# A change to a kernel

A Trainium2 kernel in raw Bass. Each change is traced through the code before it is run; then its result is given, and at the end why.

## The inputs

From the reference program:

~~~python
D_MODEL = 2048
BATCH = 1
SEQ = 256
DEPTH = 1
MEM_LEN = 256
HEAD_DIM = 128
DIFF_HEADS = 8
DIFF_HALF = HEAD_DIM // 2
DIFF_WIDTH = DIFF_HEADS * HEAD_DIM
MOBA_HEADS = 8
MOBA_WIDTH = MOBA_HEADS * HEAD_DIM
D_MIX = DIFF_WIDTH + MOBA_WIDTH
IN_COLS = 3 * DIFF_WIDTH + 3 * MOBA_WIDTH + D_MIX
MOBA_BLOCK = 256
MOBA_TOPK = 3
MOBA_Q_CHUNK = 32
DENSE_Q_BLOCK = 128
MEM_HEADS = 4
MEM_WIDTH = MEM_HEADS * HEAD_DIM
EPS = 1e-6
SPLITS = [DIFF_WIDTH, 2 * DIFF_WIDTH, 3 * DIFF_WIDTH,
          3 * DIFF_WIDTH + MOBA_WIDTH, 3 * DIFF_WIDTH + 2 * MOBA_WIDTH,
          3 * DIFF_WIDTH + 3 * MOBA_WIDTH]
kernel_name = "hybrid_diffattn_moba_gated_memxattn"
_drawn_inputs = setup_inputs
def setup_inputs(seed: int = 0) -> dict:
    key = jax.random.key(seed)
    ks = jax.random.split(key, 16)
    f32 = jnp.float32
    def w(k, shape, fan_in):
        return jax.random.normal(k, shape, f32) * fan_in ** -0.5
    def gain(k, shape):
        return 1.0 + 0.02 * jax.random.normal(k, shape, f32)
    return {
        "x": jax.random.normal(ks[0], (BATCH, SEQ, D_MODEL), f32),
        "mem": jax.random.normal(ks[1], (BATCH, MEM_LEN, D_MODEL), f32),
        "norm_mix_g": gain(ks[2], (DEPTH, D_MODEL)),
        "w_in": w(ks[3], (DEPTH, D_MODEL, IN_COLS), D_MODEL),
        "lambda_q1": 0.1 * jax.random.normal(ks[4], (DEPTH, DIFF_HALF), f32),
        "lambda_k1": 0.1 * jax.random.normal(ks[5], (DEPTH, DIFF_HALF), f32),
        "lambda_q2": 0.1 * jax.random.normal(ks[6], (DEPTH, DIFF_HALF), f32),
        "lambda_k2": 0.1 * jax.random.normal(ks[7], (DEPTH, DIFF_HALF), f32),
        "subln_g": gain(ks[8], (DEPTH, HEAD_DIM)),
        "w_out": w(ks[9], (DEPTH, D_MIX, D_MODEL), D_MIX),
        "norm_mem_g": gain(ks[10], (DEPTH, D_MODEL)),
        "mem_norm_g": gain(ks[11], (DEPTH, D_MODEL)),
        "w_q_mem": w(ks[12], (DEPTH, D_MODEL, MEM_WIDTH), D_MODEL),
        "w_kv_mem": w(ks[13], (DEPTH, D_MODEL, 2 * MEM_WIDTH), D_MODEL),
        "w_o_mem": w(ks[14], (DEPTH, MEM_WIDTH, D_MODEL), MEM_WIDTH),
        "final_g": gain(ks[15], (D_MODEL,)),
    }
def setup_inputs(seed=0):
    import zlib
    import numpy as np
    out = dict(_drawn_inputs(seed))
    spreads = {}
    factors = {'norm_mix_g': 4.109,
     'lambda_k1': 5.593,
     'lambda_q2': 5.852,
     'subln_g': 8.0,
     'norm_mem_g': 8.0,
     'mem_norm_g': 8.0,
     'final_g': 2.744}
    for name, (base, spread) in spreads.items():
        noise = np.random.default_rng([zlib.crc32(name.encode()), seed]).standard_normal(out[name].shape)
        drawn = base * np.exp(spread * noise) if base else spread * noise
        out[name] = __import__('jax').numpy.asarray(drawn.astype(out[name].dtype))
    for name, factor in factors.items():
        out[name] = (out[name] * factor).astype(out[name].dtype)
    return out
~~~

## The kernel

This version passes the check below. Parts that the changes do not touch are left out, as marked.

~~~python
from contextlib import ExitStack
import concourse.bass as bass
from concourse import mybir
F32 = mybir.dt.float32
F32R = mybir.dt.float32r
I32 = mybir.dt.int32
ACT = mybir.ActivationFunctionType
ALU = mybir.AluOpType
AX = mybir.AxisListType
P = 128
SEQ = 256
DM = 2048
NT = SEQ // P
KO = DM // P
COLS = 512
GK = 4
NG = KO // GK
HEADS = 8
PAIRS = 2 * HEADS // 2
KIND_PAIRS = HEADS // 2
HALF_D = P // 2
PAIR_HALVES = 4 * NG
SPLITS = 4
RAW = 8
EPS = 1e-6
LAM_INIT = 0.2
# ... lines 27 to 33 stand in the diff
    def __init__(self, name, maps, scale, first_pair):
        self.name, self.maps, self.scale, self.first_pair = name, maps, scale, first_pair
        self.diff = maps == 2
DIFF = Kind("diff", 2, DIFF_SCALE, 0)
MOBA = Kind("moba", 1, HEAD_SCALE, KIND_PAIRS)
TAIL = ([("out", 0, g) for g in range(3)] + [("out", 1, g) for g in range(3)]
# ... lines 40 to 43 left out
WO_HALF0 = 2 * len(TAIL)
TAIL_GROUP0 = PAIRS * 2 * NG
TAIL_HALF0 = 2 * TAIL_GROUP0
STREAM = [(what, n, g, hf) for what, n, g in TAIL for hf in range(2)] + [
    ("wo", n, 0, hf) for n in range(4) for hf in range(2)]
BLOCKS = ([("x", 0, 4), ("x", 1, 6), ("x", 2, 4), ("x", 3, 6)]
# ... lines 50 to 56 stand in the diff
def wait(engine, semaphore, value):
    if isinstance(value, int) and value <= 0:
        return
    engine.wait_ge(semaphore, value)
def program(nc, x, mem, norm_mix_g, w_in, lambda_q1, lambda_k1, lambda_q2, lambda_k2,
            subln_g, w_out, norm_mem_g, mem_norm_g, w_q_mem, w_kv_mem, w_o_mem, final_g, out):
    with ExitStack() as ctx:
        def sbuf(name, shape, dtype=F32):
            return ctx.enter_context(nc.sbuf_tensor(name, shape, dtype))
        def sem(name):
            return ctx.enter_context(nc.semaphore(name))
        w_raw = sbuf("w_raw", [P, RAW, GK // 2, COLS])
        w_hi = sbuf("w_hi", [P, SPLITS, GK // 2, COLS], F32R)
        w_lo = sbuf("w_lo", [P, SPLITS, GK // 2, COLS], F32R)
# ... lines 71 to 74 left out
        cT_hi = sbuf("cT_hi", [P, GK, SEQ], F32R)
        cT_lo = sbuf("cT_lo", [P, GK, SEQ], F32R)
        xs = sbuf("xs", [P, NT, DM])
# ... lines 78 to 87 left out
        ident = sbuf("ident", [P, P])
        dist = sbuf("dist", [P, SEQ])
        slopes = sbuf("slopes", [P, 2 * HEADS])
        mix_gain = sbuf("mix_gain", [KO, P])
        gains = sbuf("gains", [2 * KO + 1, P])
        gainsT = sbuf("gainsT", [P, 3 * KO + 1])
        small = sbuf("small", [P, 160])
        wo_hi = yT_hi[:, :, :].rearrange("p k s -> p (k s)").rearrange("p (h k n) -> p h k n", k=GK // 2, n=COLS)
        wo_lo = yT_lo[:, :, :].rearrange("p k s -> p (k s)").rearrange("p (h k n) -> p h k n", k=GK // 2, n=COLS)
# ... lines 97 to 108 left out
        qk_sb, at = carve(pool, 0, NT, COLS)
        gate_sb, at = carve(pool, at, NT, 2 * P)
        sig_sb, at = carve(pool, at, NT, 2 * P)
        prob_sb, at = carve(pool, at, 2, 2, SEQ + P)
        y_sb, at = carve(pool, at, NT, 2 * P)
        junk, at = carve(pool, at, COLS)
        assert at <= 9 * COLS
        junk_row, _ = carve(pool, 0, DM)
        lam_in, _ = carve(pool, DM, 4, HALF_D)
        lam_prod, _ = carve(pool, DM + 4 * HALF_D, 2, HALF_D)
        qm_sb, at = carve(pool, 0, NT, COLS)
        km_sb, at = carve(pool, at, NT, COLS)
        o_sb, vm_sb = qm_sb, km_sb
        qmT_sb, at = carve(pool, at, 4, SEQ)
        kmT_sb, at = carve(pool, at, 4, SEQ)
        assert at <= 8 * COLS
        mem_flat = mems[:, :, :].rearrange("p t d -> p (t d)")
        pm_sb, at = carve(mem_flat, 0, NT, 4, SEQ)
        pmT_sb, at = carve(mem_flat, at, NT, 2, 4, P)
        result = mems
        def columns(start, *shape):
            return carve(small, start, *shape)
        x_sq, at = columns(0, NT)
        x_ms, at = columns(at, NT)
        r_x, at = columns(at, NT)
        neg_r_x, at = columns(at, NT)
        newton, at = columns(at, 4)
        neg_max, at = columns(at, 2, 2, 2)
        exp_sum, at = columns(at, 2, 2, 2)
        inv_sum1, at = columns(at, 2, 2)
        mix, at = columns(at, 2, 2)
        inv_sum0, at = columns(at, 2, 2)
        inv_sq, at = columns(at, 2, 2)
        o_sq, at = columns(at, 2, 2)
        o_ms, at = columns(at, 2, 2)
        r_o, at = columns(at, 2, 2)
        y_scale, at = columns(at, 2, 2)
        lam_dot, at = columns(at, 2)
        lam_exp, at = columns(at, 2)
        neg_lam, at = columns(at, 1)
        mem_sq4, at = columns(at, NT, 4)
        mem_sq, at = columns(at, NT)
        sub_gain, at = columns(at, 1)
        warm, at = columns(at, 1)
        x1_tot, at = columns(at, NT)
        x2_tot, at = columns(at, NT)
        mem_ms, at = columns(at, NT)
        r_mem, at = columns(at, NT)
        x1_sq, at = columns(at, NT, 4)
        x1_ms, at = columns(at, NT)
        r_x1, at = columns(at, NT)
        q_scale, at = columns(at, NT)
# ... lines 161 to 172 stand in the diff
        warm_ready = sem("warm_ready")
# ... lines 174 to 179 stand in the diff
        ident_ready = sem("ident_ready")
        consts_ready = sem("consts_ready")
        gainsT_made = sem("gainsT_made")
# ... lines 183 to 238 left out
        om_made = sem("om_made")
        om_ready = sem("om_ready")
        omT_made = sem("omT_made")
        omT_hi_ready = sem("omT_hi_ready")
        omT_ready = sem("omT_ready")
        wo_done = sem("wo_done")
        x2_ready = sem("x2_ready")
        x2_summed = sem("x2_summed")
        x2_gained = sem("x2_gained")
        r_x2_steps = sem("r_x2_steps")
        r_x2_ready = sem("r_x2_ready")
        out_ready = [sem("out_ready_dve"), sem("out_ready_act")]
        out_stored = sem("out_stored")
# ... lines 252 to 258 left out
        x_tiles = x[0].rearrange("(t p) d -> p t d", p=P)
        mem_tiles = mem[0].rearrange("(t p) d -> p t d", p=P)
        out_tiles = out[0].rearrange("(t p) d -> p t d", p=P)
        block = ctx.enter_context(nc.Block())
        @block.sync
        def _(sp):
            SLABS = {("diff", 0): (0, 1), ("diff", 1): (2, 6), ("moba", 0): (3, 4), ("moba", 1): (5, 7)}
            def load_pair_half(kind, pair, local, n):
                wait(sp, lo_made, PAIR_HALVES * pair + n - RAW + 1)
                for part, slab in enumerate(SLABS[kind.name, n // (2 * NG)]):
                    sp.dma_start(w_raw[:, n % RAW, :, part * 2 * P:(part + 1) * 2 * P],
# ... lines 270 to 283 stand in the diff
            with sp.Fori(KIND_PAIRS, PAIRS) as j:
                for n in range(PAIR_HALVES):
                    load_pair_half(MOBA, j, j - KIND_PAIRS, n)
            sp.dma_start(mems[:, :, :], mem_tiles).then_inc(mem_loaded, 16)
            for i, (what, n, g, hf) in enumerate(STREAM):
                first_col = n * COLS + (COLS if what == "vm" else 0)
                sp.wait_ge(lo_made, TAIL_HALF0 + i - RAW + 1)
                for k in range(GK // 2):
                    sp.dma_start(w_raw[:, i % RAW, k], tail_groups[what][2 * g + hf][:, k, first_col:first_col + COLS]
                                 ).then_inc(half_loaded[i % RAW], 16)
            sp.wait_ge(lo_made, TAIL_HALF0 + WO_HALF0 + 2)
# ... lines 295 to 305 stand in the diff
            pool_e.memset(warm, 0.0).then_inc(warm_ready, 1)
            pool_e.iota(dist[:, :], pattern=[[1, SEQ]], base=-P, channel_multiplier=-1,
# ... lines 308 to 317 left out
                                  2.0 ** (-8.0 * (h + 1) / HEADS)).then_inc(consts_ready, 1)
        CONSTS = 2 + 2 * HEADS
# ... lines 320 to 327 stand in the diff
                        pe.matmul(acc, hi[:, k0 + k, tok], w_hi[:, slot, k], start=first and k == 0, stop=False)
                        pe.matmul(acc, hi[:, k0 + k, tok], w_lo[:, slot, k], start=False, stop=False)
                        m = pe.matmul(acc, lo[:, k0 + k, tok], w_hi[:, slot, k], start=False,
                                      stop=last and k == GK // 2 - 1)
                m.then_inc(half_done, 1)
            def transpose_block(b):
# ... lines 334 to 341 stand in the diff
                    pe.wait_ge(x1_ready, NT * (n + 1))
# ... lines 343 to 348 stand in the diff
                            m = pe.transpose(ps[:, bank + i, (k * NT + t) * P:(k * NT + t + 1) * P],
                                             rows_of[:, t, col:col + P], ident[:, :])
                    m.then_inc(block_made, 1)
            def attend(n, a, kind, yT_after):
                x_bank, y_bank = (6, 4), (7, 5)
                if n == 0:
                    for part in range(2):
                        for u in range(2):
                            for t in range(NT):
                                col = (part * 2 + u) * P
# ... lines 359 to 361 left out
                if n in (2, 3):
                    u = n - 2
                    if u == 0:
                        pe.wait_ge(qkT_ready, 2 * a + 2)
                        wait(pe, yT_ready, a)
                    banks = (x_bank[u], y_bank[u])
                    for t in (1, 0):
                        for c in range(kind.maps):
                            part = slice(c * HALF_D, (c + 1) * HALF_D) if kind.diff else slice(0, P)
                            keys = (t + 1) * P
                            col = 0 if t == 1 else SEQ
                            tok = slice(t * P, (t + 1) * P)
                            acc = ps[:, banks[c], col:col + keys]
# ... lines 375 to 385 left out
                if n in (8, 10):
# ... lines 387 to 390 left out
                    head = slice(u * P, (u + 1) * P)
                    for t, i, kt in ((0, 0, 0), (1, 1, 0), (1, 2, 1)):
                        acc = ps[:, y_bank[u], t * P:(t + 1) * P]
# ... lines 394 to 404 left out
            def project_pair(j, kind):
                for n in range(PAIR_HALVES):
                    if n == 0:
                        wait(pe, qk0_ready, j)
                        wait(pe, qk1_ready, j)
                    if n == PAIR_HALVES // 2:
                        if kind is None:
                            pe.wait_ge(gainsT_ready, 3)
                        wait(pe, v_ready, 2 * j)
                    within = n % (2 * NG)
                    if kind is None and n < 2 * NG:
                        pe.wait_ge(block_lo, n + 1)
# ... lines 417 to 424 stand in the diff
            with pe.Fori(0, WARM_UP):
                pe.matmul(ps[:, 2, 0:P], ident[:, :], ident[:, :], start=True, stop=True)
# ... lines 427 to 436 stand in the diff
            with pe.Fori(KIND_PAIRS + 1, PAIRS) as j:
                project_pair(j, MOBA)
# ... lines 439 to 442 left out
            for w, (what, n, g) in enumerate(TAIL):
                if (what, n, g) == ("out", 0, 0):
                    pe.wait_ge(qk0_ready, PAIRS)
                    pe.wait_ge(qk1_ready, PAIRS)
                if (what, n, g) == ("out", 1, 0):
                    pe.wait_ge(v_ready, 2 * PAIRS)
                if (what, n, g) == ("out", 0, 3):
                    pe.wait_ge(yT_ready, PAIRS)
# ... lines 451 to 461 left out
                hi, lo = operand[what]
# ... lines 463 to 494 left out
                if what == "vm" and g >= 2:
                    t = g - 2
                    pe.wait_ge(exp_m_ready, t + 1)
                    for kb in range(2):
                        for h in range(4):
# ... lines 500 to 534 stand in the diff
                act.wait_ge(half_loaded[i % RAW], 32 * (turn + i // RAW + 1))
                raw = w_raw[:, i % RAW]
                if tail and i in range(WO_HALF0, WO_HALF0 + SPLITS):
                    act.activation(wo_hi[:, i - WO_HALF0], raw, ACT.Copy).then_inc(hi_made, 1)
# ... lines 539 to 544 stand in the diff
                first_gain = {"x": 0, "x1": KO, "mem": 2 * KO}[source]
                act.wait_ge(block_made, 2 * b + i + 1)
                for k in (2 * i, 2 * i + 1):
                    into = cT_hi[:, k] if source == "x1" else aT_hi[:, GK * n + k]
                    gain = first_gain + GK * n + k
                    m = act.activation(into, ps[:, bank + i, (k % 2) * SEQ:(k % 2 + 1) * SEQ], ACT.Identity,
                                       scale=gainsT[:, gain:gain + 1])
                m.then_inc(block_hi, 1)
            def chunk_b_out(a, t):
                gate = ps[:, 2 + t, 2 * P:4 * P]
                act.activation(sig_sb[:, t], gate, ACT.Exp, scale=neg_r_x[:, t:t + 1])
                act.activation(gate_sb[:, t], gate, ACT.Identity, scale=r_x[:, t:t + 1]).then_inc(gate_ready, 1)
                act.activation(v_hi[:, t], ps[:, 2 + t, 0:2 * P], ACT.Identity, scale=r_x[:, t:t + 1]
                               ).then_inc(v_hi_ready, 1)
            def attend(n, a, kind):
                x_bank, y_bank = (6, 4), (7, 5)
                if n == 0:
                    act.wait_ge(half_done, PAIR_HALVES * (a + 1))
                    wait(act, y_ready, a)
                    chunk_b_out(a, 0)
                if n == 1:
                    for i, (hi, scale) in enumerate(((qT_hi, kind.scale), (kT_hi, 1.0))):
                        act.wait_ge(qkT_made, 2 * a + i + 1)
                        act.activation(hi[:, :, :].rearrange("p u s -> p (u s)"), ps[:, 4 + i, :], ACT.Copy,
                                       scale=scale).then_inc(qkT_hi_ready, 1)
                if n == 2:
                    chunk_b_out(a, 1)
                if n in (4, 5):
                    u = n - 4
                    act.wait_ge(max_ready, 2 * a + u + 1)
                    for c in range(kind.maps):
                        for t in (1, 0):
                            cols = slice(0, SEQ) if t == 1 else slice(SEQ, SEQ + P)
# ... lines 578 to 581 left out
                if n in (7, 9):
                    u = (n - 7) // 2
                    act.wait_ge(probT_made, 2 * a + u + 1)
                    act.activation(probT_hi[:, u].rearrange("p i q -> p (i q)"), ps[:, x_bank[u], 0:3 * P],
                                   ACT.Copy).then_inc(probT_hi_ready, 1)
# ... lines 587 to 593 left out
            def qk1_out(j):
                act.wait_ge(half_done, PAIR_HALVES * j + PAIR_HALVES // 2)
                act.activation(qk_sb[:, 1], ps[:, 1, :], ACT.Identity, scale=r_x[:, 1:2]).then_inc(qk1_ready, 1)
            def pair_window(j, kind):
                for n in range(PAIR_HALVES):
                    split_hi(PAIR_HALVES * j + n + 2, n + 2, 2 * j)
# ... lines 600 to 628 stand in the diff
                    act.wait_ge(x_summed, n - 5)
                if n == 12:
# ... lines 631 to 640 left out
            for i in range(2 * len(TAIL)):
# ... lines 642 to 672 left out
                if i == 48:
                    act.wait_ge(half_done, done_at("km", 0, 3))
                    act.wait_ge(r_mem_steps, 2 + RSQRT_STEPS)
# ... lines 676 to 687 left out
                    m.then_inc(exp_m_ready, 1)
            for i in range(WO_HALF0 + 2, WO_HALF0 + SPLITS):
# ... lines 690 to 724 stand in the diff
                source, n, bank = BLOCKS[b]
                first_gain = {"x": 0, "x1": KO, "mem": 2 * KO}[source]
                dve.wait_ge(block_hi, 2 * b + i + 1)
                for k in (2 * i, 2 * i + 1):
                    hi, lo = (cT_hi[:, k], cT_lo[:, k]) if source == "x1" else \
                             (aT_hi[:, GK * n + k], aT_lo[:, GK * n + k])
                    gain = first_gain + GK * n + k
                    m = dve.scalar_tensor_tensor(lo, ps[:, bank + i, (k % 2) * SEQ:(k % 2 + 1) * SEQ],
# ... lines 733 to 739 stand in the diff
                    dve.wait_ge(steps, done + 3 * i + 1)
                    dve.scalar_tensor_tensor(scratch, a, -0.5, y, ALU.mult, ALU.mult).then_inc(steps, 1)
                    dve.wait_ge(steps, done + 3 * i + 2)
                    dve.tensor_tensor(scratch, scratch, y, ALU.mult).then_inc(steps, 1)
# ... lines 744 to 751 stand in the diff
                s, gate = sig_sb[:, t, half], gate_sb[:, t, half]
                dve.tensor_scalar(s, s, 1.0, None, ALU.add).then_inc(silu_steps, 1)
# ... lines 754 to 756 left out
                dve.tensor_tensor(gate, gate, s, ALU.mult).then_inc(silu_steps, 1)
            def attend(n, a, kind, y_out_at):
                x_bank, y_bank = (6, 4), (7, 5)
                local = a - kind.first_pair
                if n == 1:
                    for i, (hi, lo, scale) in enumerate(((qT_hi, qT_lo, kind.scale), (kT_hi, kT_lo, 1.0))):
                        flat = "p u s -> p (u s)"
                        dve.wait_ge(qkT_hi_ready, 2 * a + i + 1)
                        dve.scalar_tensor_tensor(lo[:, :, :].rearrange(flat), ps[:, 4 + i, :], scale,
                                                 hi[:, :, :].rearrange(flat).bitcast(F32),
                                                 ALU.mult, ALU.subtract).then_inc(qkT_ready, 1)
                if n in (2, 3):
                    t = n - 2
                    dve.wait_ge(v_hi_ready, 2 * a + t + 1)
                    dve.scalar_tensor_tensor(v_lo[:, t], ps[:, 2 + t, 0:2 * P], r_x[:, t:t + 1],
                                             v_hi[:, t].bitcast(F32), ALU.mult, ALU.subtract).then_inc(v_ready, 1)
# ... lines 773 to 839 left out
                if n == y_out_at:
                    gain = sub_gain[:, 0:1] if kind.diff else 1.0
                    hi = yT_hi[:, bass.ds(2 * a, 2), :]
                    lo = yT_lo[:, bass.ds(2 * a, 2), :]
# ... lines 844 to 849 left out
            def qk0_out(j):
                dve.wait_ge(half_done, PAIR_HALVES * j + PAIR_HALVES // 2)
                dve.tensor_scalar(qk_sb[:, 0], ps[:, 0, :], r_x[:, 0:1], None, ALU.mult).then_inc(qk0_ready, 1)
# ... lines 853 to 858 left out
            def row_rms(sums, ms, r, steps, extra):
                dve.tensor_scalar(ms, sums, 1.0 / DM, EPS, ALU.mult, ALU.add).then_inc(steps, 1)
                dve.wait_ge(steps, extra + 1)
                rsqrt(r, ms, newton[:, 0:NT], steps, extra + 1)
            dve.wait_ge(gainsT_made, 1)
            dve.tensor_copy(gainsT[:, 0:KO], ps[:, 3, 0:KO]).then_inc(gainsT_ready, 1)
            dve.wait_ge(gainsT_ready, 1)
            block_lo_bank(0, 0)
            split_lo(0, 0)
            block_lo_bank(0, 1)
            split_lo(1, 1)
# ... lines 870 to 879 stand in the diff
                    dve.tensor_scalar(sub_gain, gainsT[:, 3 * KO:3 * KO + 1], 1.0 - LAM_INIT, None, ALU.mult
                                      ).then_inc(gainsT_ready, 1)
                if n == 7:
                    dve.wait_ge(x_summed, NT)
                    row_rms(x_sq, x_ms, r_x, r_x_steps, 0)
                    dve.tensor_scalar(neg_r_x, r_x, -1.0, None, ALU.mult).then_inc(r_x_ready, 1)
# ... lines 886 to 896 left out
                if n == 14:
                    dve.wait_ge(lam_exps, 1)
                    dve.tensor_tensor(neg_lam, lam_exp[:, 1:2], lam_exp[:, 0:1], ALU.subtract).then_inc(lam_ready, 1)
# ... lines 900 to 908 left out
            for i in range(2 * len(TAIL)):
# ... lines 910 to 928 left out
                if i == 42:
# ... lines 930 to 933 left out
                    dve.tensor_scalar(q_scale, r_x1, HEAD_SCALE, None, ALU.mult).then_inc(q_scale_ready, 1)
                    dve.wait_ge(q_scale_ready, 1)
                if i == 44:
                    dve.wait_ge(half_done, done_at("qm", 0, 3))
                    dve.tensor_scalar(qm_sb[:, 0], ps[:, 6, :], q_scale[:, 0:1], None, ALU.mult).then_inc(qm_ready, 1)
# ... lines 939 to 941 left out
                if i == 48:
                    dve.wait_ge(half_done, done_at("km", 0, 3))
                    dve.tensor_scalar(km_sb[:, 0], ps[:, 0, :], r_mem[:, 0:1], None, ALU.mult).then_inc(km_ready, 1)
# ... lines 945 to 947 left out
                if i == 52:
                    for t in range(NT):
                        dve.wait_ge(scores_m_made, t + 1)
                        banks = ps[:, (4, 0)[t]:(4, 0)[t] + 2, :].rearrange("p b (h k) -> p (b h) k", k=SEQ)
                        dve.tensor_reduce(neg_max_m[:, t], banks, axis=AX.X, op=ALU.max, negate=True
                                          ).then_inc(max_m_ready, 1)
            for i in range(WO_HALF0 + 2, WO_HALF0 + SPLITS):
# ... lines 955 to 960 stand in the diff
                dve.tensor_copy(pmT_sb[:, t, 1].rearrange("p h q -> p (h q)"), ps[:, (6, 4)[t] + 1, :]
                                ).then_inc(pmT_ready[1], 1)
# ... lines 963 to 1004 stand in the diff
    import numpy as np
    import concourse.bacc as bacc
# ... lines 1007 to 1017 left out
~~~

## The check

Each version is built for the chip and then run in the instruction-level simulator with its race detector on. The run must end, and the outputs must be finite and agree with the reference within bounds. A version can fail by a data race, a semaphore race, a deadlock, NaN or inf, wrong values, a read of memory that it has not written, or a refusal by the build. The simulator fills memory that was never written with NaN and refuses most reads of bytes that still belong to an earlier tile.

## Change 1, to the kernel above

~~~diff
--- before.py
+++ after.py
@@ -27,7 +27,6 @@
 MASKED = -3.0e38
 DIFF_SCALE = float(HALF_D) ** -0.5
 HEAD_SCALE = float(P) ** -0.5
-DVE_COLS = 5 * DM // 8
 RSQRT_SEED = float(0x5F3759DF)
 RSQRT_STEPS = 10
 class Kind:
@@ -50,7 +49,9 @@
           + [("mem", 0, 4), ("mem", 1, 6), ("x1", 0, 4), ("mem", 2, 6), ("mem", 3, 4),
              ("x1", 1, 4), ("x1", 2, 4), ("x1", 3, 4)])
 BLOCK_AFTER = {5: 4, 6: 5, 8: 6, 9: 7, 10: 8, 11: 9, 14: 10, 19: 11}
-WO_BANKS = ((2, 3, 4, 5), (0, 1, 6, 7))
+WO_PIECES = (((0, 512, 2), (512, 512, 3), (1024, 512, 4), (1536, 512, 5)),
+             ((0, 512, 0), (512, 512, 1), (1024, 512, 6), (1536, 256, 7), (1792, 256, 2)))
+X_PARTS = ((0, 256), (256, 512), (512, 1024), (1024, 1536), (1536, 2048))
 WARM_UP = 8
 def done_at(what, n, g):
     return TAIL_HALF0 + 2 * (TAIL.index((what, n, g)) + 1)
@@ -161,12 +162,14 @@
         neg_max_m, at = columns(at, NT, 4)
         sum_m, at = columns(at, NT, 4)
         inv_sum_m, at = columns(at, NT, 4)
-        x2_sq, at = columns(at, NT, 4)
+        x2_sq, at = columns(at, NT, 5)
+        x2_base, at = columns(at, NT)
         x2_ms, at = columns(at, NT)
+        x2_half, at = columns(at, NT)
         r_x2, at = columns(at, NT)
         assert at <= 160
         ps = ctx.enter_context(nc.psum_tensor("ps", [P, 8, COLS], F32))
-        x_loaded = [sem(f"x_loaded{n}") for n in range(4)]
+        x_loaded = [sem(f"x_loaded{n}") for n in range(len(X_PARTS))]
         mem_loaded = sem("mem_loaded")
         mix_gain_loaded = sem("mix_gain_loaded")
         gains_loaded = sem("gains_loaded")
@@ -174,6 +177,8 @@
         lam_loaded = sem("lam_loaded")
         final_g_loaded = sem("final_g_loaded")
         half_loaded = [sem(f"half_loaded{s}") for s in range(RAW)]
+        first_hi = sem("first_hi")
+        first_lo = sem("first_lo")
         hi_made = sem("hi_made")
         lo_made = sem("lo_made")
         half_done = sem("half_done")
@@ -270,14 +275,13 @@
                                  in_slabs[n % (2 * NG)][:, :, slab, bass.ds(2 * P * local, 2 * P)]
                                  ).then_inc(half_loaded[n % RAW], 16)
             def load_x(n):
-                sp.dma_start(xs[:, :, n * COLS:(n + 1) * COLS],
-                             x_tiles[:, :, n * COLS:(n + 1) * COLS]).then_inc(x_loaded[n], 16)
-            sp.dma_start(mix_gain[:, :], norm_mix_g[0].rearrange("(k p) -> k p", p=P)).then_inc(mix_gain_loaded, 16)
+                a, b = X_PARTS[n]
+                sp.dma_start(xs[:, :, a:b], x_tiles[:, :, a:b]).then_inc(x_loaded[n], 16)
             load_x(0)
             for n in range(PAIR_HALVES):
                 load_pair_half(DIFF, 0, 0, n)
-                if n in (0, 2, 4):
-                    load_x(n // 2 + 1)
+                if n in (0, 1, 3, 5):
+                    load_x((n + 1) // 2 + 1)
             with sp.Fori(1, KIND_PAIRS) as j:
                 for n in range(PAIR_HALVES):
                     load_pair_half(DIFF, j, j, n)
@@ -295,11 +299,11 @@
             sp.dma_start(final_gs, final_g.partition_broadcast(P)).then_inc(final_g_loaded, 16)
             sp.wait_ge(out_ready[0], 1)
             sp.dma_start(out_tiles[:, 0, :], result[:, 0, :]).then_inc(out_stored, 16)
-            sp.wait_ge(out_ready[0], 2)
-            sp.dma_start(out_tiles[:, 1, 0:DVE_COLS], result[:, 1, 0:DVE_COLS]).then_inc(out_stored, 16)
-            sp.wait_ge(out_ready[1], 1)
-            sp.dma_start(out_tiles[:, 1, DVE_COLS:DM], result[:, 1, DVE_COLS:DM]).then_inc(out_stored, 16)
-            sp.wait_ge(out_stored, 48)
+            for i, (q, engine) in enumerate(((0, 0), (2, 1), (1, 0), (3, 1))):
+                sp.wait_ge(out_ready[engine], (2, 1, 3, 2)[i])
+                cols = slice(q * COLS, (q + 1) * COLS)
+                sp.dma_start(out_tiles[:, 1, cols], result[:, 1, cols]).then_inc(out_stored, 16)
+            sp.wait_ge(out_stored, 16 * 5)
         @block.gpsimd
         def _(pool_e):
             pool_e.memset(ident[:, :], 0.0).then_inc(ident_ready, 1)
@@ -320,8 +324,14 @@
         @block.tensor
         def _(pe):
             def half_group(half, slot, banks, hi, lo, k0, first, last):
-                wait(pe, lo_made, half + 1)
+                first_half = isinstance(half, int) and half == 0
+                if first_half:
+                    pe.wait_ge(first_lo, 1)
+                else:
+                    wait(pe, lo_made, half + 1)
                 for k in range(GK // 2):
+                    if first_half and k == 1:
+                        pe.wait_ge(lo_made, 1)
                     for t in range(NT):
                         tok = slice(t * P, (t + 1) * P)
                         acc = ps[:, banks[t], :]
@@ -334,8 +344,8 @@
                 source, n, bank = BLOCKS[b]
                 rows_of = {"x": xs, "mem": mems, "x1": xs}[source]
                 before = [c for c in range(b) if BLOCKS[c][2] == bank]
-                if source == "x":
-                    pe.wait_ge(x_loaded[n], 16)
+                if source == "x" and n > 0:
+                    pe.wait_ge(x_loaded[n + 1], 16)
                 if source == "mem":
                     pe.wait_ge(mem_loaded, 16)
                 if source == "x1":
@@ -343,6 +353,8 @@
                 if before:
                     pe.wait_ge(block_lo, 2 * (before[-1] + 1))
                 for i in range(2):
+                    if source == "x" and n == 0:
+                        pe.wait_ge(x_loaded[i], 16)
                     for k in range(2):
                         for t in range(NT):
                             col = n * COLS + (2 * i + k) * P
@@ -417,8 +429,12 @@
                     half_group(PAIR_HALVES * j + n, n % SPLITS, (0, 1) if n < 2 * NG else (2, 3),
                                aT_hi, aT_lo, within * (GK // 2), within == 0, within == 2 * NG - 1)
                     if kind is None:
-                        if n in (1, 3):
-                            transpose_block(2 + n // 2)
+                        if n in (0, 2, 4):
+                            transpose_block(1 + n // 2)
+                        if n == 1:
+                            pe.wait_ge(gains_loaded, 48)
+                            pe.transpose(ps[:, 2, 0:2 * KO + 1], gains[:, :], ident[0:2 * KO + 1, 0:2 * KO + 1]
+                                         ).then_inc(gainsT_made, 1)
                     else:
                         attend(n, j - 1, kind, 13)
             pe.wait_ge(ident_ready, 2)
@@ -427,10 +443,6 @@
             pe.wait_ge(mix_gain_loaded, 16)
             pe.transpose(ps[:, 3, 0:KO], mix_gain[:, :], ident[0:KO, 0:KO]).then_inc(gainsT_made, 1)
             transpose_block(0)
-            pe.wait_ge(gains_loaded, 48)
-            pe.transpose(ps[:, 2, 0:2 * KO + 1], gains[:, :], ident[0:2 * KO + 1, 0:2 * KO + 1]
-                         ).then_inc(gainsT_made, 1)
-            transpose_block(1)
             project_pair(0, None)
             with pe.Fori(1, KIND_PAIRS + 1) as j:
                 project_pair(j, DIFF)
@@ -500,35 +512,55 @@
                             m = pe.transpose(ps[:, (6, 4)[t] + kb, h * P:(h + 1) * P],
                                              pm_sb[:, t, h, kb * P:(kb + 1) * P], ident[:, :])
                         m.then_inc(pmT_made, 1)
+            def memory_output(t, heads):
+                for h in heads:
+                    head = slice(h * P, (h + 1) * P)
+                    pe.matmul(ps[:, t, head], pmT_sb[:, t, 0, h], vm_sb[:, 0, head], start=True, stop=False)
+                    m = pe.matmul(ps[:, t, head], pmT_sb[:, t, 1, h], vm_sb[:, 1, head], start=False, stop=True)
+                return m
+            def transpose_output(t):
+                pe.wait_ge(om_ready, t + 1)
+                for h in range(4):
+                    m = pe.transpose(ps[:, 6 + t, h * P:(h + 1) * P], o_sb[:, t, h * P:(h + 1) * P], ident[:, :])
+                m.then_inc(omT_made, 1)
+            def project_output(t, piece):
+                col, width, bank = WO_PIECES[t][piece]
+                tok = slice(t * P, (t + 1) * P)
+                acc = ps[:, bank, 0:width]
+                if piece == 0:
+                    pe.wait_ge(omT_hi_ready, t + 1)
+                def split_rows(h):
+                    half = 2 * (col // COLS) + h // 2
+                    cols = slice(col % COLS, col % COLS + width)
+                    if half < SPLITS:
+                        return wo_hi[:, half, h % 2, cols], wo_lo[:, half, h % 2, cols]
+                    return w_hi[:, half % SPLITS, h % 2, cols], w_lo[:, half % SPLITS, h % 2, cols]
+                for h in range(4):
+                    if t == 0 and h % 2 == 0:
+                        pe.wait_ge(lo_made, TAIL_HALF0 + WO_HALF0 + 2 * piece + h // 2 + 1)
+                    hi, lo = split_rows(h)
+                    pe.matmul(acc, cT_hi[:, h, tok], hi, start=h == 0, stop=False)
+                    pe.matmul(acc, cT_hi[:, h, tok], lo, start=False, stop=False)
+                if piece == 0:
+                    pe.wait_ge(omT_ready, t + 1)
+                for h in range(4):
+                    m = pe.matmul(acc, cT_lo[:, h, tok], split_rows(h)[0], start=False, stop=h == 3)
+                m.then_inc(wo_done, 1)
             pe.wait_ge(vm_ready, NT)
             for t in range(NT):
                 pe.wait_ge(pmT_ready[0], t + 1)
                 pe.wait_ge(pmT_ready[1], t + 1)
-                for h in range(4):
-                    head = slice(h * P, (h + 1) * P)
-                    pe.matmul(ps[:, t, head], pmT_sb[:, t, 0, h], vm_sb[:, 0, head], start=True, stop=False)
-                    m = pe.matmul(ps[:, t, head], pmT_sb[:, t, 1, h], vm_sb[:, 1, head], start=False, stop=True)
-                m.then_inc(om_made, 1)
-            for t in range(NT):
-                pe.wait_ge(om_ready, t + 1)
-                for h in range(4):
-                    m = pe.transpose(ps[:, 6 + t, h * P:(h + 1) * P], o_sb[:, t, h * P:(h + 1) * P], ident[:, :])
-                m.then_inc(omT_made, 1)
-            for t in range(NT):
-                pe.wait_ge(omT_ready, t + 1)
-                tok = slice(t * P, (t + 1) * P)
-                for n in range(4):
-                    acc = ps[:, WO_BANKS[t][n], :]
-                    for h in range(4):
-                        half = 2 * n + h // 2
-                        if t == 0 and h % 2 == 0:
-                            pe.wait_ge(lo_made, TAIL_HALF0 + WO_HALF0 + half + 1)
-                        hi = wo_hi[:, half, h % 2] if n < 2 else w_hi[:, half % SPLITS, h % 2]
-                        lo = wo_lo[:, half, h % 2] if n < 2 else w_lo[:, half % SPLITS, h % 2]
-                        pe.matmul(acc, cT_hi[:, h, tok], hi, start=h == 0, stop=False)
-                        pe.matmul(acc, cT_hi[:, h, tok], lo, start=False, stop=False)
-                        m = pe.matmul(acc, cT_lo[:, h, tok], hi, start=False, stop=h == 3)
-                    m.then_inc(wo_done, 1)
+                if t == 0:
+                    memory_output(0, range(4)).then_inc(om_made, 1)
+            memory_output(1, (0, 1))
+            transpose_output(0)
+            memory_output(1, (2, 3)).then_inc(om_made, 1)
+            project_output(0, 0)
+            transpose_output(1)
+            for piece in (1, 2, 3):
+                project_output(0, piece)
+            for piece in range(len(WO_PIECES[1])):
+                project_output(1, piece)
         @block.scalar
         def _(act):
             def split_hi(half, i, turn, tail=False):
@@ -539,6 +571,10 @@
                     return
                 behind = 2 * SPLITS if tail and i >= WO_HALF0 else SPLITS
                 wait(act, half_done, half - behind + 1)
+                if isinstance(half, int) and half == 0:
+                    act.activation(w_hi[:, 0, 0], raw[:, 0], ACT.Copy).then_inc(first_hi, 1)
+                    act.activation(w_hi[:, 0, 1], raw[:, 1], ACT.Copy).then_inc(hi_made, 1)
+                    return
                 act.activation(w_hi[:, i % SPLITS], raw, ACT.Copy).then_inc(hi_made, 1)
             def block_hi_bank(b, i):
                 source, n, bank = BLOCKS[b]
@@ -600,29 +636,30 @@
                     attend(n, j - 1, kind)
                     if n == PAIR_HALVES // 2:
                         qk1_out(j)
-            act.dma_start(gains[0:KO, :], norm_mem_g[0].rearrange("(k p) -> k p", p=P)).then_inc(gains_loaded, 16)
-            act.dma_start(gains[KO:2 * KO, :], mem_norm_g[0].rearrange("(k p) -> k p", p=P)
-                          ).then_inc(gains_loaded, 16)
-            act.dma_start(gains[2 * KO:2 * KO + 1, :], subln_g).then_inc(gains_loaded, 16)
+            act.dma_start(mix_gain[:, :], norm_mix_g[0].rearrange("(k p) -> k p", p=P)).then_inc(mix_gain_loaded, 16)
             act.wait_ge(warm_ready, 1)
             act.activation(warm, warm, ACT.Exp).then_inc(warm_ready, 1)
             act.wait_ge(gainsT_ready, 1)
             block_hi_bank(0, 0)
             split_hi(0, 0, 0)
             block_hi_bank(0, 1)
+            act.dma_start(gains[0:KO, :], norm_mem_g[0].rearrange("(k p) -> k p", p=P)).then_inc(gains_loaded, 16)
+            act.dma_start(gains[KO:2 * KO, :], mem_norm_g[0].rearrange("(k p) -> k p", p=P)
+                          ).then_inc(gains_loaded, 16)
+            act.dma_start(gains[2 * KO:2 * KO + 1, :], subln_g).then_inc(gains_loaded, 16)
             split_hi(1, 1, 0)
             block_hi_bank(1, 0)
             block_hi_bank(1, 1)
             for n in range(PAIR_HALVES):
+                if n in (3, 4, 5, 6):
+                    block_hi_bank((n + 1) // 2, (n + 1) % 2)
                 split_hi(n + 2, n + 2, 0)
-                if n in (2, 3, 4, 5):
-                    block_hi_bank(1 + n // 2, n % 2)
                 if n == 2:
                     for i, vec in enumerate((lambda_q1, lambda_k1, lambda_q2, lambda_k2)):
                         act.dma_start(lam_in[:, i], vec[0].partition_broadcast(P)).then_inc(lam_loaded, 16)
                 if n == 6:
-                    for q in range(4):
-                        act.wait_ge(x_loaded[q], 16)
+                    for part_loaded in x_loaded:
+                        act.wait_ge(part_loaded, 16)
                 if n in (6, 7):
                     act.activation(junk_row, xs[:, n - 6, :], ACT.Square,
                                    accum_out=x_sq[:, n - 6:n - 5]).then_inc(x_summed, 1)
@@ -690,35 +727,48 @@
                 split_hi(TAIL_HALF0 + i, i, 2 * PAIRS, True)
             for t in range(NT):
                 if t == 1:
+                    split_hi(TAIL_HALF0 + WO_HALF0 + SPLITS, WO_HALF0 + SPLITS, 2 * PAIRS, True)
                     act.wait_ge(half_done, done_at("vm", 0, 3))
                     act.activation(vm_sb[:, 1], ps[:, 3, :], ACT.Identity, scale=r_mem[:, 1:2]).then_inc(vm_ready, 1)
                 act.wait_ge(pmT_made, 2 * t + 1)
                 act.activation(pmT_sb[:, t, 0].rearrange("p h q -> p (h q)"), ps[:, (6, 4)[t], :], ACT.Copy
                                ).then_inc(pmT_ready[0], 1)
-            for i in range(WO_HALF0 + SPLITS, WO_HALF0 + 2 * SPLITS):
+            split_hi(TAIL_HALF0 + WO_HALF0 + SPLITS + 1, WO_HALF0 + SPLITS + 1, 2 * PAIRS, True)
+            for t in range(NT):
+                act.wait_ge(omT_made, t + 1)
+                act.activation(cT_hi[:, :, t * P:(t + 1) * P],
+                               ps[:, 6 + t, :].rearrange("p (h q) -> p h q", q=P), ACT.Copy
+                               ).then_inc(omT_hi_ready, 1)
+                i = WO_HALF0 + SPLITS + 2 + t
                 split_hi(TAIL_HALF0 + i, i, 2 * PAIRS, True)
-                if i - WO_HALF0 - SPLITS in (1, 2):
-                    t = i - WO_HALF0 - SPLITS - 1
-                    act.wait_ge(omT_made, t + 1)
-                    act.activation(cT_hi[:, :, t * P:(t + 1) * P],
-                                   ps[:, 6 + t, :].rearrange("p (h q) -> p h q", q=P), ACT.Copy
-                                   ).then_inc(omT_hi_ready, 1)
+            pieces = 0
             for t in range(NT):
-                for n in range(4):
-                    act.wait_ge(x2_ready, 4 * t + n + 1)
-                    act.activation(junk[:, :], xs[:, t, n * COLS:(n + 1) * COLS], ACT.Square,
+                for n, (col, width, _) in enumerate(WO_PIECES[t]):
+                    pieces += 1
+                    act.wait_ge(x2_ready, pieces)
+                    act.activation(junk[:, 0:width], xs[:, t, col:col + width], ACT.Square,
                                    accum_out=x2_sq[:, t, n:n + 1]).then_inc(x2_summed, 1)
-                    act.wait_ge(x2_summed, 4 * t + n + 1)
-            act.wait_ge(x2_gained, 4 * NT)
+                    act.wait_ge(x2_summed, pieces)
+            act.wait_ge(x2_gained, pieces)
             act.wait_ge(r_x2_ready, NT)
-            act.activation(result[:, 1, DVE_COLS:DM], result[:, 1, DVE_COLS:DM], ACT.Identity,
-                           scale=r_x2[:, 1:2]).then_inc(out_ready[1], 1)
+            for q in (2, 3):
+                cols = slice(q * COLS, (q + 1) * COLS)
+                act.activation(result[:, 1, cols], result[:, 1, cols], ACT.Identity,
+                               scale=r_x2[:, 1:2]).then_inc(out_ready[1], 1)
         @block.vector
         def _(dve):
             def split_lo(half, i, tail=False):
                 over_yT = tail and i in range(WO_HALF0, WO_HALF0 + SPLITS)
                 hi = wo_hi[:, i - WO_HALF0] if over_yT else w_hi[:, i % SPLITS]
                 lo = wo_lo[:, i - WO_HALF0] if over_yT else w_lo[:, i % SPLITS]
+                if isinstance(half, int) and half == 0:
+                    dve.wait_ge(first_hi, 1)
+                    dve.tensor_tensor(lo[:, 0], w_raw[:, 0, 0], hi[:, 0].bitcast(F32), ALU.subtract
+                                      ).then_inc(first_lo, 1)
+                    dve.wait_ge(hi_made, 1)
+                    dve.tensor_tensor(lo[:, 1], w_raw[:, 0, 1], hi[:, 1].bitcast(F32), ALU.subtract
+                                      ).then_inc(lo_made, 1)
+                    return
                 dve.wait_ge(hi_made, half + 1)
                 dve.tensor_tensor(lo, w_raw[:, i % RAW], hi.bitcast(F32), ALU.subtract).then_inc(lo_made, 1)
             def block_lo_bank(b, i):
@@ -733,7 +783,7 @@
                                                  gainsT[:, gain:gain + 1], hi.bitcast(F32),
                                                  ALU.mult, ALU.subtract)
                 m.then_inc(block_lo, 1)
-            def rsqrt(y, a, scratch, steps, done, ready=None):
+            def rsqrt(y, a, scratch, steps, done):
                 dve.tensor_scalar(y.bitcast(I32), a.bitcast(I32), -0.5, RSQRT_SEED, ALU.mult, ALU.add
                                   ).then_inc(steps, 1)
                 for i in range(3):
@@ -744,8 +794,6 @@
                     dve.wait_ge(steps, done + 3 * i + 3)
                     dve.scalar_tensor_tensor(y, scratch, 1.5, y, ALU.add, ALU.mult).then_inc(steps, 1)
                 dve.wait_ge(steps, done + RSQRT_STEPS)
-                if ready is not None:
-                    dve.sem_inc(ready, 1)
             def silu_piece(a, i):
                 t, half = i // 2, slice((i % 2) * P, (i % 2 + 1) * P)
                 dve.wait_ge(gate_ready, 2 * a + t + 1)
@@ -870,10 +918,10 @@
             block_lo_bank(1, 0)
             block_lo_bank(1, 1)
             for n in range(PAIR_HALVES):
+                if n in (3, 4, 5, 6):
+                    block_lo_bank((n + 1) // 2, (n + 1) % 2)
                 split_lo(n + 2, n + 2)
-                if n in (2, 3, 4, 5):
-                    block_lo_bank(1 + n // 2, n % 2)
-                if n == 0:
+                if n == 2:
                     dve.wait_ge(gainsT_made, 2)
                     dve.tensor_copy(gainsT[:, KO:3 * KO + 1], ps[:, 2, 0:2 * KO + 1]).then_inc(gainsT_ready, 1)
                     dve.wait_ge(gainsT_ready, 2)
@@ -955,6 +1003,7 @@
                 split_lo(TAIL_HALF0 + i, i, True)
             for t in range(NT):
                 if t == 1:
+                    split_lo(TAIL_HALF0 + WO_HALF0 + SPLITS, WO_HALF0 + SPLITS, True)
                     dve.wait_ge(half_done, done_at("vm", 0, 3))
                     dve.tensor_scalar(vm_sb[:, 0], ps[:, 2, :], r_mem[:, 0:1], None, ALU.mult).then_inc(vm_ready, 1)
                 dve.wait_ge(pmT_made, 2 * t + 2)
@@ -963,42 +1012,62 @@
             dve.wait_ge(exp_m_ready, NT)
             dve.reciprocal(inv_sum_m, sum_m).then_inc(inv_m_ready, 1)
             dve.wait_ge(inv_m_ready, 1)
-            for i in range(SPLITS):
-                split_lo(TAIL_HALF0 + WO_HALF0 + SPLITS + i, WO_HALF0 + SPLITS + i, True)
-                if i < NT:
-                    dve.wait_ge(om_made, i + 1)
-                    dve.tensor_tensor(o_sb[:, i].rearrange("p (h d) -> p h d", d=P),
-                                      ps[:, i, :].rearrange("p (h d) -> p h d", d=P),
-                                      inv_sum_m[:, i].unsqueeze(2).to_broadcast([P, 4, P]), ALU.mult
-                                      ).then_inc(om_ready, 1)
-                else:
-                    t = i - NT
-                    dve.wait_ge(omT_hi_ready, t + 1)
-                    tok = slice(t * P, (t + 1) * P)
-                    dve.tensor_tensor(cT_lo[:, :, tok], ps[:, 6 + t, :].rearrange("p (h q) -> p h q", q=P),
-                                      cT_hi[:, :, tok].bitcast(F32), ALU.subtract).then_inc(omT_ready, 1)
+            for t in range(NT):
+                dve.wait_ge(om_made, t + 1)
+                dve.tensor_tensor(o_sb[:, t].rearrange("p (h d) -> p h d", d=P),
+                                  ps[:, t, :].rearrange("p (h d) -> p h d", d=P),
+                                  inv_sum_m[:, t].unsqueeze(2).to_broadcast([P, 4, P]), ALU.mult
+                                  ).then_inc(om_ready, 1)
+                dve.wait_ge(omT_hi_ready, t + 1)
+                tok = slice(t * P, (t + 1) * P)
+                dve.tensor_tensor(cT_lo[:, :, tok], ps[:, 6 + t, :].rearrange("p (h q) -> p h q", q=P),
+                                  cT_hi[:, :, tok].bitcast(F32), ALU.subtract).then_inc(omT_ready, 1)
+                if t == 0:
+                    i = WO_HALF0 + SPLITS + 1
+                    split_lo(TAIL_HALF0 + i, i, True)
+            for i in range(WO_HALF0 + SPLITS + 2, WO_HALF0 + 2 * SPLITS):
+                split_lo(TAIL_HALF0 + i, i, True)
             dve.wait_ge(final_g_loaded, 16)
+            pieces = 0
             for t in range(NT):
-                for n in range(4):
-                    dve.wait_ge(wo_done, 4 * t + n + 1)
-                    cols = slice(n * COLS, (n + 1) * COLS)
-                    dve.tensor_tensor(xs[:, t, cols], xs[:, t, cols], ps[:, WO_BANKS[t][n], :], ALU.add
+                column = slice(t, t + 1)
+                last = len(WO_PIECES[t]) - 1
+                for n, (col, width, bank) in enumerate(WO_PIECES[t]):
+                    pieces += 1
+                    dve.wait_ge(wo_done, pieces)
+                    cols = slice(col, col + width)
+                    dve.tensor_tensor(xs[:, t, cols], xs[:, t, cols], ps[:, bank, 0:width], ALU.add
                                       ).then_inc(x2_ready, 1)
-                    dve.wait_ge(x2_ready, 4 * t + n + 1)
+                    dve.wait_ge(x2_ready, pieces)
                     dve.tensor_tensor(result[:, t, cols], xs[:, t, cols], final_gs[:, cols], ALU.mult
                                       ).then_inc(x2_gained, 1)
-                done = t * (2 + RSQRT_STEPS)
-                dve.wait_ge(x2_summed, 4 * (t + 1))
-                dve.tensor_reduce(x2_tot[:, t:t + 1], x2_sq[:, t], axis=AX.X, op=ALU.add).then_inc(r_x2_steps, 1)
-                dve.wait_ge(r_x2_steps, done + 1)
-                dve.tensor_scalar(x2_ms[:, t:t + 1], x2_tot[:, t:t + 1], 1.0 / DM, EPS, ALU.mult, ALU.add
+                    if n == last - 1:
+                        dve.wait_ge(x2_summed, pieces)
+                        dve.tensor_reduce(x2_tot[:, column], x2_sq[:, t, 0:last], axis=AX.X, op=ALU.add
+                                          ).then_inc(r_x2_steps, 1)
+                        dve.wait_ge(r_x2_steps, 9 * t + 1)
+                        dve.tensor_scalar(x2_base[:, column], x2_tot[:, column], 1.0 / DM, EPS, ALU.mult, ALU.add
+                                          ).then_inc(r_x2_steps, 1)
+                a, half, y, s = x2_ms[:, column], x2_half[:, column], r_x2[:, column], newton[:, column]
+                dve.wait_ge(r_x2_steps, 9 * t + 2)
+                dve.wait_ge(x2_summed, pieces)
+                dve.tensor_scalar(a, x2_sq[:, t, last:last + 1], 1.0 / DM, x2_base[:, column], ALU.mult, ALU.add
                                   ).then_inc(r_x2_steps, 1)
-                dve.wait_ge(r_x2_steps, done + 2)
-                rsqrt(r_x2[:, t:t + 1], x2_ms[:, t:t + 1], newton[:, t:t + 1], r_x2_steps, done + 2, r_x2_ready)
-                dve.wait_ge(x2_gained, 4 * (t + 1))
-                cols = slice(0, DM if t == 0 else DVE_COLS)
-                dve.tensor_scalar(result[:, t, cols], result[:, t, cols], r_x2[:, t:t + 1], None, ALU.mult
-                                  ).then_inc(out_ready[0], 1)
+                dve.wait_ge(r_x2_steps, 9 * t + 3)
+                dve.tensor_scalar(half, a, -0.5, None, ALU.mult)
+                dve.tensor_scalar(y.bitcast(I32), a.bitcast(I32), -0.5, RSQRT_SEED, ALU.mult, ALU.add
+                                  ).then_inc(r_x2_steps, 1)
+                for i in range(3):
+                    dve.wait_ge(r_x2_steps, 9 * t + 4 + 2 * i)
+                    dve.scalar_tensor_tensor(s, half, y, y, ALU.mult, ALU.mult).then_inc(r_x2_steps, 1)
+                    dve.wait_ge(r_x2_steps, 9 * t + 5 + 2 * i)
+                    dve.scalar_tensor_tensor(y, s, 1.5, y, ALU.add, ALU.mult
+                                             ).then_inc(r_x2_steps if i < 2 else r_x2_ready, 1)
+                dve.wait_ge(r_x2_ready, t + 1)
+                dve.wait_ge(x2_gained, pieces)
+                for cols in (slice(0, DM),) if t == 0 else (slice(0, COLS), slice(COLS, 2 * COLS)):
+                    dve.tensor_scalar(result[:, t, cols], result[:, t, cols], y, None, ALU.mult
+                                      ).then_inc(out_ready[0], 1)
 _INS = ["x", "mem", "norm_mix_g", "w_in", "lambda_q1", "lambda_k1", "lambda_q2", "lambda_k2",
         "subln_g", "w_out", "norm_mem_g", "mem_norm_g", "w_q_mem", "w_kv_mem", "w_o_mem", "final_g"]
 def kernel(**inputs):
~~~

### Trace

1. The diff, in order.
 - Constants: `DVE_COLS` goes. `WO_PIECES` replaces `WO_BANKS`, with four pieces for t=0 and five for t=1, the fifth 256 columns in bank 2. `X_PARTS` gives five x loads.
 - `small`: `x2_sq` widens to [2,5]; `x2_base` and `x2_half` are new.
 - Semaphores: `first_hi` and `first_lo` are new, and `x_loaded` has five entries.
 - SP: x parts go between weight halves, mix_gain moves to the ACT queue, and output tile 1 is stored in four quarters.
 - PE: the first half is split by k; transposes of blocks 1 to 3 and the gains move into `project_pair`; the tail becomes `memory_output`, `transpose_output` and `project_output`.
 - ACT: half 0 is split in two, the gains DMAs come later, wo splits interleave with the tail, and there are nine squares.
 - DVE: half 0 is split, block and wo splits are reordered, the sum is partial, and the rsqrt is inlined with `half`.

2. Space in `small`. Columns through `q_scale` come to 99. `neg_max_m`, `sum_m` and `inv_sum_m` add 24, giving 123. `x2_sq` takes 10 (133), `x2_base` 2, `x2_ms` 2, `x2_half` 2, `r_x2` 2, giving 141. The assert allows 160.

3. x loads. `(n + 1) // 2 + 1` for n = 0, 1, 3, 5 gives parts 1, 2, 3, 4. Block 0 waits `x_loaded[i]` for columns 0–255 and 256–511; block n>0 waits `x_loaded[n + 1]`, so block 1 waits part 2, which is 512–1023. Block 3 waits part 4, 1536–2047. The square waits for all five. The loads cover each read.

4. Half 0. ACT writes `w_hi[:, 0, 0]` (first_hi 1), then `w_hi[:, 0, 1]` (hi_made 1). DVE waits each and increments `first_lo`, then `lo_made` once. PE waits `first_lo` 1 for k=0 and `lo_made` 1 for k=1. `hi_made` and `lo_made` still count one per half. In the Fori loops `half` is not an int, and in the tail it is nonzero, so the special branch runs once.

5. Could the moved transposes deadlock the start? PE n=0 needs lo_made 1 and block_lo 1, both produced before block 1. PE then transposes block 1, which ACT and DVE take before `split_hi(2)` and `split_lo(2)`. PE n=2 needs lo_made 3, from DVE's n=0 trip. Block 2 follows PE n=2; ACT and DVE take it at their n=3 and n=4, and `split_lo(4)`, needed by PE n=4, is at n=2, earlier. Block 3 follows PE n=4 and waits block_lo 4 for banks 6 and 7. DVE takes it at n=5 and 6, before PE n=6 and n=7 need block_lo 7 and 8. `split_hi(7)` at n=5 needs half_done 4, already passed. No cycle.

6. Gains. DVE waits `gainsT_made` 2 at n=2, and PE provides it after n=1. The gains transpose writes bank 2; projection first uses banks 2 and 3 at n=8, after `pe.wait_ge(gainsT_ready, 3)`. That wait follows DVE's copies from both banks.

7. Does the tail deadlock? PE writes `memory_output(0)` (om_made 1), then heads 0, 1 of t=1, then waits om_ready 1. DVE supplies that after `split_lo` of wo half 4, whose hi ACT makes at its t=1 step. PE finishes t=1 (om_made 2) before `project_output(0, 0)`. ACT takes omT_made 1 after wo half 5, then DVE gives omT_ready 1, splits half 5, and waits om_made 2, already reached. `transpose_output(1)` follows `project_output(0, 0)`, so omT_made 2 arrives without depending on halves 6 and 7. ACT splits those after each t, and DVE after its loop. SP's load of wo half 7 needs lo_made only through wo half 0. The chain moves.

8. Finish counts. Per t, `r_x2_steps` gets reduce 1, base 2, a 3, seed 4, then s 5, y 6, s 7, y 8, s 9; the last y goes to `r_x2_ready`. Waits 9t+4 through 9t+9 agree. For t=0 `last` is 3: the sum covers 0:3 and column 3 is added. For t=1 it covers 0:4 and column 4. `half` carries no increment of its own, but the seed op behind it on DVE does, and the reader waits for that count. The Trainium skill says one intervening DVE op removes the stale same-engine read; here the seed stands between.

9. Outputs. out_ready[0] reaches 3: tile 0, then quarters 0 and 1. out_ready[1] reaches 2: quarters 2 and 3. SP's waits (2, 1, 3, 2) match and 80 stored matches five DMAs.

10. PSUM banks in the projection. t=0 writes banks 2, 3, 4, 5. Banks 2 and 3 held vm, read before `vm_ready` NT, which PE waits for. Banks 4 and 5 held pmT of t=1, covered by both `pmT_ready` waits. t=1 pieces 0 and 1 write banks 0 and 1, read by DVE before om_ready; PE waited 1 and 2 in `transpose_output`. Pieces 2 and 3 write 6 and 7, read for the cT split before `omT_ready` 2, waited at piece 0 of t=1. All are closed.

11. The fifth piece of t=1 is `(1792, 256, 2)`. Its `acc` is `ps[:, 2, 0:256]`. Bank 2 was last written by t=0 piece 0 (512 columns) and is read by DVE in `dve.tensor_tensor(xs[:, t, cols], xs[:, t, cols], ps[:, bank, 0:width], ALU.add).then_inc(x2_ready, 1)` with pieces=1. What holds PE until that read ends? `project_output(1, 4)` skips the `lo_made` wait (t==0 only) and both `piece == 0` waits. PE never waits on `x2_ready`.

12. Could an earlier PE wait imply it? PE's last waits in the tail are `lo_made` through wo half 7, `omT_hi_ready` 2 and `omT_ready` 2. DVE makes all its `lo_made` and `omT_ready` increments before `dve.wait_ge(final_g_loaded, 16)`, hence before the x2 loop. ACT's omT_hi_ready also comes first. None follows the first x2 add, so nothing orders the bank 2 read before the write with `start=True`. If final_g arrives late, DVE can read piece 8's sums as piece 0. The Trainium skill adds that a TensorE write and a VectorE read in one bank and quadrant collide.

13. Weighing: starts, counts, spaces and output stores hold. The unordered pair in bank 2, PE write of piece 8 against DVE read of piece 0, stands on every schedule as an ordering fault even when timing separates them. In usual timing the values would come out right, so the race detector is the expected reporter. The forecast is a data race.

Verdict before the run: it fails with a data race (chance of passing: 7 in 100).

### Result

The version failed with a data race.

~~~text
PsumBankConflict: PSUM bank conflict (core 0): PE WRITE(ps) and the earlier DVE READ(ps) both use PSUM bank 2, partitions 0-31, and nothing orders them: the earlier instruction is DVE instruction #670 and engine PE is only synchronized with DVE instructions through #669.
Prior Instruction I-4384 : DVE TensorTensor wait:S[wo_done]>=1 out=[dt.float32@xs_set:[[4096, 128], [1, 512]]] in=[dt.float32@xs_set:[[4096, 128], [1, 512]], dt.float32@ps_set+1024:[[4096, 128], [1, 512]]] op=AluOpType.add  update:S[x2_ready]++1
Current Instruction I-2747 :  PE Matmult out=[dt.float32@ps_set+1024:[[4096, 128], [1, 256]]] in=[dt.float32r@w_hi_set+2304:[[4096, 128], [1, 256]], dt.float32r@cT_hi_set+128:[[1024, 128], [1, 128]]] start_tensor_calc=True stop_tensor_calc=False tile_size=(128, 128) tile_position=(0, 0) 
~~~

## Trying a fix

Steps 11 and 12 found it: the PE Matmult 256 columns wide is `(1792, 256, 2)`, and DVE instruction #670, waiting `wo_done` >= 1, is piece 0's add. PE is synchronized only through #669. PE needs that add's `x2_ready` increment before reusing bank 2.

~~~diff
--- before.py
+++ after.py
@@ -561,4 +561,6 @@
                 project_output(0, piece)
             for piece in range(len(WO_PIECES[1])):
+                if WO_PIECES[1][piece][2] == WO_PIECES[0][0][2]:
+                    pe.wait_ge(x2_ready, 1)
                 project_output(1, piece)
         @block.scalar
~~~

The add that reads bank 2 makes `x2_ready` 1, so PE's wait orders the fifth piece after it. That add needs only `wo_done` 1, already made by PE, and final_g, so no cycle arises. Later `x2_ready` increments follow the counted one on DVE. No other piece reuses a projection bank, and the finish counts agree. The remaining risk is a fault hidden in the finish, such as the `half` read without its own increment. Chance of passing: 88 in 100.

The patched version passed the check.

The run confirms that the wait cures the bank 2 fault and that no second fault stood behind it in the simulator; the patched version was not run on a chip. The forecast's "needs only `wo_done` 1, already made by PE, and final_g" is too narrow: DVE must first finish the om, omT and wo work queued ahead, which PE's earlier waits already cover. The patch gives up starting the fifth piece before that add has ended.

## Why change 1 failed

Two engines that use one PSUM bank and quadrant need an order between them. The rule comes from the message, and the Trainium skill's page "PSUM — Partial Sum Buffer" backs it: such accesses at once collide. The old `WO_BANKS` gave the eight pieces eight different banks, so no piece reused another's; the ninth piece takes bank 2 again.

On a chip an overlap would raise `PSUM_COLLISION`, and a late read would take the wrong sums. Seven pieces lie between, so an actual overlap is unlikely, but nothing excludes it (not run).

The trace in hindsight. Steps 11 and 12 decided it: they name the pair that the message prints and show that each PE wait on DVE listed there is met before the x2 loop.

Step 7 has a false count. "SP's load of wo half 7 needs lo_made only through wo half 0" is off by one: `lo_made, TAIL_HALF0 + i - RAW + 1` with i = `WO_HALF0` + 7 gives `TAIL_HALF0 + WO_HALF0`, which the half before wo half 0 already meets. The same step says om_made 2 is "already reached" when DVE waits for it; no line guarantees that, though PE reaches it with no further wait, so the no-deadlock finding stands.

Step 1 says that the transposes of blocks 1 to 3 move into `project_pair`; blocks 2 and 3 were already there, at n = 1 and 3, and the change moves them to n = 2 and 4, so only block 1 and the gains are new to it.

The column total 141, the `r_x2_steps` counts and the 80 stored recount correctly. The patched version, with only the wait added, settles the start-up, tail deadlock and counting doubts in the simulator.

To carry over. When a change gives a second accumulation a PSUM bank that an earlier one used, find a wait on the writing engine that can be met only after the earlier reader's read has ended, whether on that reader's own semaphore or through another engine that waited for it; waits on that reader's earlier work do not order it.
